# A change to a kernel

A Trainium2 kernel in raw Bass for eight cores. Each change is traced through the code before it is run; then its result is given, and at the end why.

## The inputs

From the reference program:

~~~python
D_MODEL = 1024
BATCH = 8
SEQ = 2048
DEPTH = 1
CHUNK = 64
HEAD_DIM = 64
D_FF = 2816
EPS = 1e-6
NEG_INF = -1e30
H_A = 8
KV_A = 2
G_A = H_A // KV_A
WINDOW_A = 128
BACK_A = WINDOW_A // CHUNK
H_B = 8
BACK_B = 8
REL_CLIP = 128
N_REL = 2 * REL_CLIP + 1
QA = H_A * HEAD_DIM
KVA = KV_A * HEAD_DIM
QB = H_B * HEAD_DIM
D_IN = QA + 2 * KVA + 3 * QB
SPLITS = (QA, QA + KVA, QA + 2 * KVA, QA + 2 * KVA + QB, QA + 2 * KVA + 2 * QB)
D_MIX = QA + QB
N_MOD = 9
kernel_name = "hybrid_chunk_causal_swa_sink_relbias_macaron"
def setup_inputs(seed: int = 0) -> dict:
    key = jax.random.key(seed)
    ks = jax.random.split(key, 32)
    f32 = jnp.float32
    def w(k, shape, fan_in, mult=1.0):
        return jax.random.normal(k, shape, f32) * (mult * fan_in ** -0.5)
    def gain(k, n):
        return 1.0 + 0.05 * jax.random.normal(k, (DEPTH, n), f32)
    def bias(k, n):
        return 0.02 * jax.random.normal(k, (DEPTH, n), f32)
    return {
        "x": jax.random.normal(ks[0], (BATCH, SEQ, D_MODEL), f32),
        "c": jax.random.normal(ks[1], (BATCH, D_MODEL), f32),
        "w_ada": w(ks[2], (DEPTH, D_MODEL, N_MOD * D_MODEL), D_MODEL, 0.3),
        "b_ada": bias(ks[3], N_MOD * D_MODEL),
        "g_pre_ffn1": gain(ks[4], D_MODEL),
        "w_gate1": w(ks[5], (DEPTH, D_MODEL, D_FF), D_MODEL),
        "w_up1": w(ks[6], (DEPTH, D_MODEL, D_FF), D_MODEL),
        "w_down1": w(ks[7], (DEPTH, D_FF, D_MODEL), D_FF),
        "g_post_ffn1": gain(ks[8], D_MODEL),
        "g_pre_mix": gain(ks[9], D_MODEL),
        "w_in": w(ks[10], (DEPTH, D_MODEL, D_IN), D_MODEL),
        "b_in": bias(ks[11], D_IN),
        "sinks_a": jax.random.normal(ks[12], (DEPTH, H_A), f32),
        "rel_bias_b": 0.5 * jax.random.normal(ks[13], (DEPTH, H_B, N_REL), f32),
        "g_grp_a": gain(ks[14], QA),
        "g_grp_b": gain(ks[15], QB),
        "w_out": w(ks[16], (DEPTH, D_MIX, D_MODEL), D_MIX),
        "b_out": bias(ks[17], D_MODEL),
        "g_post_mix": gain(ks[18], D_MODEL),
        "g_pre_ffn2": gain(ks[19], D_MODEL),
        "w_gate2": w(ks[20], (DEPTH, D_MODEL, D_FF), D_MODEL),
        "w_up2": w(ks[21], (DEPTH, D_MODEL, D_FF), D_MODEL),
        "w_down2": w(ks[22], (DEPTH, D_FF, D_MODEL), D_FF),
        "g_post_ffn2": gain(ks[23], D_MODEL),
    }
~~~

## The kernel

This version passes the check below. Parts that the changes do not touch are left out, as marked.

~~~python
import numpy as np
from contextlib import ExitStack
import concourse.bass as bass
import concourse.mybir as mybir
from concourse.bass_utils import run_bass_kernel_spmd
F32 = mybir.dt.float32
BF16 = mybir.dt.bfloat16
AF = mybir.ActivationFunctionType
ALU = mybir.AluOpType
D = 1024
SEQ = 2048
DFF = 2816
NJ = DFF // 128
TPH = 8
NSLOT = 3
NFIRST = 7
# ... lines 17 to 22 stand in the diff
        self.cnt = {}
        self.last_w = {}
        self.readers = {}
# ... lines 26 to 31 stand in the diff
        if cur:
            self.reg_prev[region] = dict(cur)
            self.reg_cur[region] = {}
    def _need(self, eng, ev, needs):
        key, val = ev
        if self.known[eng].get(key, 0) >= val:
# ... lines 38 to 44 stand in the diff
            ev = self.last_w.get(r)
            if ev is not None:
                if eng == 'pe' and ev[0] == own:
                    continue
                self._need(eng, ev, needs)
        strict = eng != 'pe'
        for w in writes:
            ev = self.last_w.get(w)
# ... lines 53 to 84 left out
    idx = []
# ... lines 86 to 91 left out
    return np.array(idx, dtype=np.int64)
# ... lines 93 to 100 left out
    for ko, koff in enumerate((-1, 0)):
# ... lines 102 to 114 left out
def build_nc(stage=3, dbg=False):
    nc = bass.Bass("TRN2", target_bir_lowering=False)
    def din(name, shape, dt=F32):
        return nc.dram_tensor(name, list(shape), dt, kind="ExternalInput")
# ... lines 119 to 140 left out
    def sb(name, shape, dt):
        return es.enter_context(nc.sbuf_tensor(name, list(shape), dt))
    X = sb("X", [128, TPH, D], F32)
    HT = sb("HT", [128, 8, 1024], BF16)
    R1 = sb("R1", [128, 11264], F32)
    R2 = sb("R2", [128, 11264], F32)
# ... lines 147 to 151 left out
    GG = sb("GG", [128, 1024], F32)
# ... lines 153 to 155 left out
    XH = sb("XH", [128, 2, 1024], F32)
# ... lines 157 to 170 left out
    ST = sb("ST", [128, 128], F32)
    BHL = sb("BHL", [128, 1664], BF16)
    ONES = sb("ONES", [128, 128], BF16)
    PSALL = es.enter_context(nc.psum_tensor("psall", [128, 8, 512], F32))
# ... lines 175 to 193 left out
    QAT = R2b[:, 0:4096].rearrange("p (g t) -> p g t", t=1024)
    QBT = R2b[:, 4096:8192].rearrange("p (g t) -> p g t", t=1024)
    KBT = R2b[:, 8192:12288].rearrange("p (g t) -> p g t", t=1024)
    KAT = R2b[:, 12288:13312]
    VA = R2b[:, 13312:14352].rearrange("p (t e) -> p t e", e=130)
    VB = R2b[:, 14352:18512].rearrange("p (t e) -> p t e", e=520)
    NPT = 6
# ... lines 201 to 203 left out
    S = Sched()
# ... lines 205 to 212 left out
    ring_state = {'issued': 0, 'cycle': 0}
# ... lines 214 to 234 left out
    def ring_keys(i):
        assert ring_state['issued'] > i, (i, ring_state)
        return [("ring", ring_slot[i])] + slot_keys(ring_slot[i])
    def ring_release(i):
        ring_free[ring_slot[i]] = True
        ring_pump()
# ... lines 241 to 252 left out
    def plan_half(hf):
        plan = {}
        def add(tag, item, slot=None):
            plan[tag] = len(ring_items)
            ring_items.append(item)
            if slot is None:
                slot = ring_state['cycle']
                ring_state['cycle'] = (slot + 1) % NSLOT
            ring_slot.append(slot)
        def ada(i, hh, slot=None):
            add(("ada", i, hh), full(wada_d[2 * i + hh]), slot)
        for g in range(11):
            if hf == 0 and g in (8, 9):
                for n in ((0, 1) if g == 8 else (2, 3, 4, 5)):
                    ada(2 + n // 2, n % 2, 8 + n % 2)
            add(("gu", 0, g), full(wgu_d[0][g]), g if hf == 0 and 3 <= g < 8 else None)
# ... lines 269 to 275 stand in the diff
            add(("gu", 1, g), full(wgu_d[1][g]))
        for g in range(NFIRST):
            add(("gu", 1, g + 11), full(wgu_d[1][g]))
        if hf == 0:
            for n in range(4):
                r = (TPH + 2 * n) * 128
                add(("xp", n), xpair(x_d[r:r + 256, :].rearrange("(a p) d -> p a d", p=128)))
        return plan
    plans = [plan_half(0), plan_half(1)]
    def ps_key(i):
        return ("ps", i)
    def dma_sp(out, in_, writes, reads=(), ch=None, regions=()):
        S.op('sp', lambda e: e.dma_start(out=out, in_=in_), reads=reads, writes=writes,
             dma=ch, regions=regions)
    def x_load(t, r0, reads=()):
# ... lines 291 to 297 left out
        for n, (i, hh) in enumerate(((1, 0), (1, 1), (0, 0), (0, 1))):
# ... lines 299 to 337 left out
        for i, (dst, src, key) in enumerate(((MASK, maskB_d, ("qbp", 1)),
                                             (EB[:].rearrange("p a h q -> p (a h q)"), rbT_d, ("eb",)),
                                             (EA[:].rearrange("p a h q -> p (a h q)"), biasA_d, ("ea",)))):
# ... lines 341 to 347 left out
        bank = 7
        def fn(e):
            ins = None
            for cc in range(4):
                for k in range(8):
                    ins = e.matmul(PS[bank][:, cc:cc + 1], lhsT=lhs[:, k, cc * 128:(cc + 1) * 128],
                                   rhs=SC[:, k:k + 1], start=(k == 0), stop=(k == 7))
            return ins
# ... lines 356 to 361 left out
        idx = plans[0][("ada", i, hh)]
# ... lines 363 to 381 left out
    XBUF = [(XHB[:, 0, 0:1024], [("xh", 0)]), (XHB[:, 1, 0:1024], [("xh", 1)]),
            (YB[:], [("yb", 0), ("yb", 1)]), (SG1B, [("sg", 1)])]
    def rstd_act(c, c3):
        c2 = newst(1)
        S.op('act', lambda e: e.activation(out=ST[:, c2:c2 + 1], in_=ST[:, c:c + 1], func=AF.Sqrt, bias=EPSC[:, 0:1], scale=1.0),
             reads=[("st", c), ("epsc",)], writes=[("st", c2)])
        S.op('dve', lambda e: e.reciprocal(out=ST[:, c3:c3 + 1], in_=ST[:, c2:c2 + 1]),
             reads=[("st", c2)], writes=[("st", c3)])
    def rstd(c, c3, n=1):
# ... lines 391 to 397 stand in the diff
        front_scale(src, keys, xb, front_square(src, keys, root or rstd))
    def front_square(src, keys, root=rstd):
# ... lines 400 to 422 stand in the diff
        def fn(e):
            ins = None
            for k in range(8):
                bk, c0 = where(k)
# ... lines 427 to 433 stand in the diff
                     [("HT", t, k)], bk != bank)
    def start_block(s):
        for t in range(4):
            src, skeys = XBUF[t]
            front(X[:, t, :], [("X", t)], t, rstd_act)
            def fn(e, t=t, src=src):
                ins = None
                for k in range(8):
                    ins = e.transpose(out=PSB[:, k // 2, (k % 2) * 512 + t * 128:(k % 2) * 512 + (t + 1) * 128],
                                      in_=src[:, k * 128:(k + 1) * 128], identity=IDENTB[:])
                return ins
            S.op('pe', fn, reads=skeys + [("identb",)], writes=[ps_key(b) for b in range(4)])
    def start_block_evac(s):
        for k in range(8):
            mod_evac(s, k, HT[:, k, 0:512], PSB[:, k // 2, (k % 2) * 512:(k % 2) * 512 + 512], ps_key(k // 2),
# ... lines 449 to 471 stand in the diff
            if hf == 0:
                x_load(t, (TPH + t) * 128)
    def gu_order(n):
        o = [(g, jj, 0) for g in range(n) for jj in range(2)] + [(g, jj, 1) for g in range(n) for jj in range(2)]
        return o + [(g, jj, tb) for g in range(n, 11) for jj in range(2) for tb in range(2)]
# ... lines 477 to 479 left out
    def gu_phase(hf, f, order, hooks, after_g, wd_at):
        plan = plans[hf]
# ... lines 482 to 488 left out
        last = {}
        for i, (g, jj, tb) in enumerate(order):
            last[g] = i
        for i, (g, jj, tb) in enumerate(order):
# ... lines 493 to 501 left out
            def fn(e, rb=rb, jj=jj, tb=tb, bG=bG, bU=bU):
                ins = None
                for k in range(8):
                    e.matmul(PS[bG][:], lhsT=rb[:, k, jj * 128:(jj + 1) * 128],
                             rhs=HT[:, k, tb * 512:(tb + 1) * 512], start=(k == 0), stop=(k == 7))
                for k in range(8):
                    ins = e.matmul(PS[bU][:], lhsT=rb[:, k, 256 + jj * 128:256 + (jj + 1) * 128],
                                   rhs=HT[:, k, tb * 512:(tb + 1) * 512], start=(k == 0), stop=(k == 7))
                return ins
# ... lines 511 to 531 left out
                        def fn(e, t=t, hh=hh, bk=bk, g=g):
                            ins = None
                            for j in (2 * g, 2 * g + 1):
                                ins = e.matmul(PS[bk][:], lhsT=AT[:, t // 4, j, (t % 4) * 128:(t % 4 + 1) * 128],
                                               rhs=WD[:, j, hh * 512:(hh + 1) * 512], start=(j == 0), stop=(j == NJ - 1))
                            return ins
# ... lines 538 to 540 left out
                def fn(e, t=t, hh=hh, bk=bk):
                    ins = None
                    for j in range(NJ):
                        ins = e.matmul(PS[bk][:], lhsT=AT[:, t // 4, j, (t % 4) * 128:(t % 4 + 1) * 128],
                                       rhs=WD[:, j, hh * 512:(hh + 1) * 512], start=(j == 0), stop=(j == NJ - 1))
                    return ins
# ... lines 547 to 551 left out
    def mixer(hf):
        plan = plans[hf]
# ... lines 554 to 568 left out
        def proj_T(tag, g, dst3, gi, bcol, name, tb, bank):
            idx = plan[tag]
            slot = ring_slot[idx]
            def fn(e):
                ins = None
                for k in range(8):
                    ins = e.matmul(PS[bank][:], lhsT=RING[:, slot, k, g * 128:(g + 1) * 128],
# ... lines 576 to 582 stand in the diff
            idx = plan[tag]
            slot = ring_slot[idx]
            def fn(e):
                for k in range(8):
                    e.matmul(PS[bank][:], lhsT=HT[:, k, t * 128:(t + 1) * 128], rhs=RING[:, slot, k, 0:512],
# ... lines 588 to 594 stand in the diff
        def proj_VA(tag, t, bank):
            idx = plan[tag]
            slot = ring_slot[idx]
            def fn(e):
                for k in range(8):
                    e.matmul(PS[bank][:, 0:128], lhsT=HT[:, k, t * 128:(t + 1) * 128],
# ... lines 601 to 607 stand in the diff
        for v in (R2b[:, 18512:21584], QPX[:]):
            S.op('pool', (lambda e, v=v: e.memset(v, 0.0)), writes=[("qap", 0), ("qap", 1), ("qbp", 0), ("qbp", 1)],
                 regions=("R2",))
        S.op('pool', lambda e: e.memset(VA.rearrange("p t (h e) -> p t h e", e=65)[:, :, :, 64:65], 1.0),
             writes=[("vaones",)], regions=("R2",))
# ... lines 613 to 625 stand in the diff
                if tag == ("win", 1) and g == 2:
# ... lines 627 to 650 stand in the diff
                    ins = e.matmul(PS[bank][:], lhsT=RING[:, slot, k, part * 256 + jj * 128:part * 256 + (jj + 1) * 128],
# ... lines 652 to 658 stand in the diff
                S.op('dve', lambda e: e.scalar_tensor_tensor(out=SG[:, 1, :], in0=SG[:, 1, :], scalar=1.0, in1=PS[bank][:],
                                                             op0=ALU.add, op1=ALU.mult),
                     reads=[("sg", 1), ps_key(bank)], writes=[("sg", 1)])
            else:
                S.op('dve', lambda e: e.scalar_tensor_tensor(out=AT[:, 0, j, :], in0=SG[:, 1, :], scalar=0.5,
                                                             in1=PS[bank][:], op0=ALU.mult, op1=ALU.mult),
# ... lines 665 to 700 stand in the diff
            koA = [ko for ko in (-1, 0) if M + ko >= 0]
            koB = [ko for ko in (-4, -3, -2, -1, 0) if M + ko >= 0]
            lst = [("A", kv, ko) for kv in range(2) for ko in koA] + [("B", quad, ko) for ko in koB for quad in range(2)]
            for x, (kind, a, ko) in enumerate(lst):
                units.append((m, kind, a, ko, x, len(lst)))
        NU = len(units)
        SBANKS = (0, 1, 5)
        tyB = {0: 0, -1: 1, -2: 2, -3: 2, -4: 3}
        def kv_src(m, koff):
            mk = m + koff
            if mk >= 0:
                ka = KAT[:, mk * 128:(mk + 1) * 128]
                kb = lambda j: KBT[:, j, mk * 128:(mk + 1) * 128]
                kk = [("KAT", None, mk // 4)], [("KBT", j, mk // 4) for j in range(4)], [("VA", mk), ("vaones",)], [("VB", mk), ("vbones",)]
# ... lines 715 to 718 left out
            return ka, kb, VAP[:, pk, :], VBP[:, pk, :], [[("kvp", i)] for i in range(4)]
        def pads(m):
            qb_ = m % 2
            tl = slice(m * 128, (m + 1) * 128)
            qbv = QBP[qb_].rearrange("p (j r) q -> p j r q", r=2)
# ... lines 724 to 732 stand in the diff
            qb_ = m % 2
            sb_ = SBANKS[u % 3]
            pi = u % NPT
            if kind == "A":
                def fn(e):
                    e.matmul(PS[sb_][:], lhsT=IDENTB[:], rhs=EA[:, ko + 1, a * 4:(a + 1) * 4, :].rearrange("p h q -> p (h q)"),
                             start=True, stop=False)
                    return e.matmul(PS[sb_][:], lhsT=ka, rhs=QAP[qb_][:, a, :, :].rearrange("p g q -> p (g q)"),
                                    start=False, stop=True)
                rd = kk[0] + [("qap", qb_), ("ea",), ("identb",)]
            else:
                def fn(e):
                    ins = e.matmul(PS[sb_][:], lhsT=IDENTB[:],
                                   rhs=EB[:, tyB[ko], a * 4:(a + 1) * 4, :].rearrange("p h q -> p (h q)"),
                                   start=True, stop=False)
                    for jj in range(2):
                        j = a * 2 + jj
                        ins = e.matmul(PS[sb_][:, jj * 256:(jj + 1) * 256], lhsT=kb(j),
                                       rhs=QBP[qb_][:, 2 * j:2 * j + 2, :].rearrange("p h q -> p (h q)"),
# ... lines 752 to 758 stand in the diff
                pads(m + 1)
        started = set()
        def oslot(i, m):
            bank = 2 + i // 7
            first = (m, bank) not in started
            started.add((m, bank))
            return bank, (i % 7) * 65, first
        def pv_unit(u):
            m, kind, a, ko, x, n = units[u]
            ka, kb, va, vb, kk = kv_src(m, ko)
            pi = u % NPT
            slots = [oslot((8 if kind == "B" else 0) + 4 * a + i, m) for i in range(4)]
            def fn(e):
                ins = None
                for i in range(4):
                    bk, c, st_ = slots[i]
                    rhs = va[:, a * 65:(a + 1) * 65] if kind == "A" else vb[:, (4 * a + i) * 65:(4 * a + i + 1) * 65]
                    ins = e.matmul(PS[bk][:, c:c + 65], lhsT=PT[pi][:, i * 128:(i + 1) * 128], rhs=rhs, start=st_,
# ... lines 777 to 783 stand in the diff
            c = newst(16)
            stk = lambda c0, n: [("st", c0 + i) for i in range(n)]
            packs = ((2, 0, 7), (3, 7, 7), (4, 14, 2))
            for bk_, i0, nh in packs:
# ... lines 788 to 806 stand in the diff
            for grp in range(2):
# ... lines 808 to 814 stand in the diff
        def o_scale(m, v):
            yb = m % 2
            c5 = v["o"]
            for grp in range(2):
                S.op('dve', (lambda e, grp=grp: e.tensor_scalar(out=YB[:, grp * 512:(grp + 1) * 512],
# ... lines 820 to 840 stand in the diff
                def fn2(e, hh=hh):
                    for k in range(8):
                        e.matmul(PS[6 + hh][:], lhsT=HT[:, k, m * 128:(m + 1) * 128], rhs=WOUT[:, hh, k, :],
                                 start=(k == 0), stop=False)
# ... lines 845 to 977 stand in the diff
        load_gg(2)
        o = [(g, jj, 1) for g in range(NFIRST, NFIRST + 3) for jj in range(2)]
        o += [(10, jj, tb) for jj in range(2) for tb in range(2)]
        return o + [(g + 11, jj, 1) for g in range(NFIRST) for jj in range(2)]
    def save_kv():
        for i, (dst, src, keys) in enumerate((
                (KAP[:], KAT[:, 512:1024], [("KAT", None, 1)]),
                (KBP[:], KBT[:, :, 512:1024], [("KBT", j, 1) for j in range(4)]),
                (VAP[:], VA[:, 4:8, :], [("VA", t) for t in range(4, 8)] + [("vaones",)]),
                (VBP[:], VB[:, 4:8, :], [("VB", t) for t in range(4, 8)] + [("vbones",)]))):
            dma_sp(dst, src, [("kvp", i)], reads=keys, ch=("kv", i), regions=("R2",))
# ... lines 989 to 1044 left out
    for n, (i, hh) in enumerate(((1, 0), (1, 1), (0, 0), (0, 1))):
        ada_mm(ADAB[n][0], [("adab", n)] + ADAB[n][1], i, hh)
        if n == 1:
            make_gmod(0)
    ring_free[8] = ring_free[9] = True
    ring_pump()
    start_block_evac(0)
    first_tiles()
# ... lines 1053 to 1059 stand in the diff
        rest = mixer(hf)
        gu_phase(hf, 1, rest, {}, {}, wd_late)
        down_final(hf)
        if hf == 0:
            load_gg(0)
    sem_keys = sorted(S.cnt.keys(), key=str)
# ... lines 1066 to 1068 left out
    def run_engine(e, name):
        for needs, fn, key, inc in S.ops[name]:
# ... lines 1071 to 1073 left out
            ins.then_inc(sems[key], inc)
# ... lines 1075 to 1107 left out
        idx = np.clip(q_ - s_ - koff * 128, -128, 128) + 128
# ... lines 1109 to 1149 left out
~~~

## The check

Each version is built for the chip and then run in the instruction-level simulator with its race detector on. The run must end, and the outputs must be finite and agree with the reference within bounds. A version can fail by a data race, a semaphore race, a deadlock, NaN or inf, wrong values, a read of memory that it has not written, or a refusal by the build. The simulator fills memory that was never written with NaN and refuses most reads of bytes that still belong to an earlier tile.

## Change 1, to the kernel above

~~~diff
--- before.py
+++ after.py
@@ -17,6 +17,8 @@
 EPS = 1e-6
 NEGM = -30000.0
 ENGS = ('pe', 'act', 'dve', 'pool', 'sp')
+EST = {'pe': 0.2, 'act': 0.62, 'dve': 0.68, 'pool': 0.6, 'sp': 0.1}
+LAT = 0.2
 class Sched:
     def __init__(self):
         self.ops = {e: [] for e in ENGS}
@@ -26,6 +28,40 @@
         self.known = {e: {} for e in ENGS}
         self.reg_prev = {}
         self.reg_cur = {}
+        self.restart()
+    def restart(self):
+        self.t = {e: 0.0 for e in ENGS}
+        self.tdma = 0.0
+        self.tw = {}
+        self.tr = {}
+    def avail(self, eng, reads, writes):
+        t = 0.0
+        for k in list(reads) + list(writes):
+            e, f = self.tw.get(k, (eng, 0.0))
+            t = max(t, f + (0.0 if e == eng else LAT))
+        for k in writes:
+            for e, f in self.tr.get(k, {}).items():
+                t = max(t, f + (0.0 if e == eng else LAT))
+        return t
+    def model(self, eng, reads, writes, dma, cost):
+        t0 = max(self.t[eng], self.avail(eng, reads, writes))
+        if dma is None:
+            end = t0 + (EST[eng] if cost is None else cost)
+            self.t[eng] = end
+        else:
+            self.t[eng] = t0 + 0.6
+            if eng == 'pool':
+                self.tdma = max(self.tdma, t0) + (6.0 if cost is None else cost)
+                end = self.tdma + 2.0
+            else:
+                end = t0 + 4.0
+            eng = 'dma'
+        for k in writes:
+            self.tw[k] = (eng, end)
+            self.tr[k] = {}
+        for k in reads:
+            d = self.tr.setdefault(k, {})
+            d[eng] = max(d.get(eng, 0.0), end)
     def phase(self, region):
         prev = self.reg_prev.setdefault(region, {})
         cur = self.reg_cur.setdefault(region, {})
@@ -38,7 +74,8 @@
             return
         if needs.get(key, 0) < val:
             needs[key] = val
-    def op(self, eng, fn, reads=(), writes=(), dma=None, regions=()):
+    def op(self, eng, fn, reads=(), writes=(), dma=None, regions=(), cost=None):
+        self.model(eng, reads, writes, dma, cost)
         needs = {}
         own = ('E', eng)
         for r in reads:
@@ -269,7 +306,7 @@
         if hf == 0:
             for n in range(8):
                 ada(5 + n // 2, n % 2)
-        for tag, i in ((("win", 3, 0), 3), (("win", 4, 0), 4), (("win", 0), 0), (("win", 1), 1), (("win", 2), 2),
+        for tag, i in ((("win", 4, 0), 4), (("win", 3, 0), 3), (("win", 0), 0), (("win", 1), 1), (("win", 2), 2),
                        (("win", 4, 1), 4), (("win", 3, 1), 3)):
             add(tag, part256(win4_d) if i == 4 else full(win_d[i]))
         for g in range(11):
@@ -391,7 +428,7 @@
         k0 = [("st", c + i) for i in range(n)]
         k1 = [("st", c3 + i) for i in range(n)]
         S.op('pool', lambda e: e.tensor_scalar(out=ST[:, c3:c3 + n], in0=ST[:, c:c + n], scalar1=EPS, scalar2=None, op0=ALU.add),
-             reads=k0, writes=k1)
+             reads=k0, writes=k1, cost=0.35)
         S.op('pool', lambda e: e.tensor_tensor(out=ST[:, c3:c3 + n], in0=ST[:, c3:c3 + n], in1=NHALF[:, 0:n], op=ALU.pow),
              reads=k1 + [("nhalf",)], writes=k1)
     def front(src, keys, xb, root=None):
@@ -400,23 +437,23 @@
         c = newst(1)
         c3 = newst(1)
         S.op('act', lambda e: e.activation(out=JNK[:], in_=src, func=AF.Square, scale=1.0 / 32, accum_out=ST[:, c:c + 1]),
-             reads=keys, writes=[("sg", 0), ("st", c)])
+             reads=keys, writes=[("sg", 0), ("st", c)], cost=1.25)
         root(c, c3)
         return c3
     def front_scale(src, keys, xb, c3):
         dst, dkeys = XBUF[xb]
         S.op('dve', lambda e: e.tensor_scalar(out=dst, in0=src, scalar1=ST[:, c3:c3 + 1], scalar2=None, op0=ALU.mult),
-             reads=keys + [("st", c3)], writes=dkeys)
+             reads=keys + [("st", c3)], writes=dkeys, cost=0.7)
     def mod_evac(s, k, dst, psrc, pkey, wkeys, on_act):
         rd = [pkey, ("gmod", s), ("modt", 3 * s, 0), ("modt", 3 * s, 1)]
         sh = MODT[:, 3 * s * 8 + k:3 * s * 8 + k + 1]
         if on_act:
             S.op('act', lambda e: e.activation(out=dst, in_=psrc, func=AF.Identity, bias=sh, scale=GMOD[:, s, k:k + 1]),
-                 reads=rd, writes=wkeys)
+                 reads=rd, writes=wkeys, cost=0.38)
         else:
             S.op('dve', lambda e: e.tensor_scalar(out=dst, in0=psrc, scalar1=GMOD[:, s, k:k + 1], scalar2=sh,
                                                   op0=ALU.mult, op1=ALU.add),
-                 reads=rd, writes=wkeys)
+                 reads=rd, writes=wkeys, cost=0.28)
     def back(s, t, xb, bank, split=True):
         src, skeys = XBUF[xb]
         where = lambda k: (bank + 1, (k - 4) * 128) if split and k >= 4 else (bank, k * 128)
@@ -427,7 +464,7 @@
                 ins = e.transpose(out=PSB[:, bk, c0:c0 + 128], in_=src[:, k * 128:(k + 1) * 128],
                                   identity=IDENTB[:])
             return ins
-        S.op('pe', fn, reads=skeys + [("identb",)], writes=[ps_key(bank)] + ([ps_key(bank + 1)] if split else []))
+        S.op('pe', fn, reads=skeys + [("identb",)], writes=[ps_key(bank)] + ([ps_key(bank + 1)] if split else []), cost=0.65)
         for k in range(8):
             bk, c0 = where(k)
             mod_evac(s, k, HT[:, k, t * 128:(t + 1) * 128], PSB[:, bk, c0:c0 + 128], ps_key(bk),
@@ -449,23 +486,28 @@
                      [("HT", t, k) for t in range(4)], (k // 2) % 2 == 1)
     def postnorm_residual(t, b0, b1, final, hf):
         assert b1 == b0 + 1
-        post_add(t, b0, b1, final, hf, post_square(b0, b1))
+        c3 = post_square(b0, b1)
+        post_gate(t, b0, b1)
+        post_add(t, final, hf, c3)
     def post_square(b0, b1):
         c = newst(1)
         c3 = newst(1)
         S.op('act', lambda e: e.activation(out=JNK.rearrange("p (a b) -> p a b", a=2), in_=PSALL[:, b0:b0 + 2, :],
                                            func=AF.Square, scale=1.0 / 32, accum_out=ST[:, c:c + 1]),
-             reads=[ps_key(b0), ps_key(b1)], writes=[("sg", 0), ("st", c)])
+             reads=[ps_key(b0), ps_key(b1)], writes=[("sg", 0), ("st", c)], cost=1.25)
         rstd(c, c3)
         return c3
-    def post_add(t, b0, b1, final, hf, c3):
+    def post_gate(t, b0, b1):
+        xb = t % 2
+        S.op('dve', lambda e: e.tensor_tensor(
+            out=XH[:, xb, :].rearrange("p (a b) -> p a b", a=2), in0=PSALL[:, b0:b0 + 2, :],
+            in1=GG[:].rearrange("p (a b) -> p a b", a=2), op=ALU.mult),
+            reads=[ps_key(b0), ps_key(b1), ("gg",)], writes=[("xh", xb)], cost=1.25)
+    def post_add(t, final, hf, c3):
         xb = t % 2
         S.op('dve', lambda e: e.scalar_tensor_tensor(
-            out=XH[:, xb, :].rearrange("p (a b) -> p a b", a=2), in0=PSALL[:, b0:b0 + 2, :], scalar=ST[:, c3:c3 + 1],
-            in1=GG[:].rearrange("p (a b) -> p a b", a=2), op0=ALU.mult, op1=ALU.mult),
-            reads=[ps_key(b0), ps_key(b1), ("st", c3), ("gg",)], writes=[("xh", xb)])
-        S.op('dve', lambda e: e.tensor_tensor(out=X[:, t, :], in0=X[:, t, :], in1=XH[:, xb, :], op=ALU.add),
-             reads=[("X", t), ("xh", xb)], writes=[("X", t)])
+            out=X[:, t, :], in0=XH[:, xb, :], scalar=ST[:, c3:c3 + 1], in1=X[:, t, :], op0=ALU.mult, op1=ALU.add),
+            reads=[("X", t), ("xh", xb), ("st", c3)], writes=[("X", t)], cost=1.25)
         if final:
             r0 = (hf * TPH + t) * 128
             dma_sp(out_d[r0:r0 + 128, :], X[:, t, :], writes=[], reads=[("X", t)], ch=("o", t))
@@ -576,7 +618,7 @@
                                    rhs=HT[:, k, tb * 512:(tb + 1) * 512], start=(k == 0), stop=(k == 7))
                 return ins
             S.op('pe', fn, reads=ring_keys(idx) + [("HT", tb * 4 + tt, k) for tt in range(4) for k in range(8)],
-                 writes=[ps_key(bank)])
+                 writes=[ps_key(bank)], cost=1.73)
             dst = dst3[:, gi, tb * 512:(tb + 1) * 512] if gi is not None else dst3[:, tb * 512:(tb + 1) * 512]
             evac_T(dst, bank, bcol, (name, gi, tb))
         def proj_V(tag, t, bank):
@@ -588,7 +630,7 @@
                              start=(k == 0), stop=False)
                 return e.matmul(PS[bank][:], lhsT=ONES[:, :], rhs=BHL[:, 0:512], start=False, stop=True)
             S.op('pe', fn, reads=ring_keys(idx) + [("HT", t, k) for k in range(8)] + [("ones",), ("bhi",), ("blo",)],
-                 writes=[ps_key(bank)])
+                 writes=[ps_key(bank)], cost=1.95)
             S.op('act', lambda e: e.copy(out=VB[:, t, :].rearrange("p (h e) -> p h e", e=65)[:, :, 0:64],
                                          in_=PS[bank][:].rearrange("p (h d) -> p h d", d=64)),
                  reads=[ps_key(bank)], writes=[("VB", t)], regions=("R2",))
@@ -601,7 +643,7 @@
                              rhs=RING[:, slot, k, 128:256], start=(k == 0), stop=False)
                 return e.matmul(PS[bank][:, 0:128], lhsT=ONES[:, :], rhs=BHL[:, 512:640], start=False, stop=True)
             S.op('pe', fn, reads=ring_keys(idx) + [("HT", t, k) for k in range(8)] + [("ones",), ("bhi",), ("blo",)],
-                 writes=[ps_key(bank)])
+                 writes=[ps_key(bank)], cost=0.6)
             S.op('dve', lambda e: e.tensor_copy(out=VA[:, t, :].rearrange("p (h e) -> p h e", e=65)[:, :, 0:64],
                                                 in_=PS[bank][:, 0:128].rearrange("p (h d) -> p h d", d=64)),
                  reads=[ps_key(bank)], writes=[("VA", t)], regions=("R2",))
@@ -613,13 +655,13 @@
         S.op('pool', lambda e: e.memset(VB.rearrange("p t (h e) -> p t h e", e=65)[:, :, :, 64:65], 1.0),
              writes=[("vbones",)], regions=("R2",))
         trio = ((("win", 0), QAT, 48, "QAT"), (("win", 1), QBT, 52, "QBT"), (("win", 2), KBT, 56, "KBT"))
-        for t in range(4):
-            proj_V(("win", 3, 0), t, t)
-        ring_release(plan[("win", 3, 0)])
         proj_T(("win", 4, 0), 0, KAT, None, 60, "KAT", 0, 0)
         for t in range(4):
             proj_VA(("win", 4, 0), t, 1 + t % 3)
         ring_release(plan[("win", 4, 0)])
+        for t in range(4):
+            proj_V(("win", 3, 0), t, t)
+        ring_release(plan[("win", 3, 0)])
         n = 0
         for tag, dst3, b0, name in trio:
             for g in range(4):
@@ -627,24 +669,15 @@
                     back(1, 7, 1, 4)
                 proj_T(tag, g, dst3, g, b0 + g, name, 0, n % 4)
                 n += 1
+        S.restart()
         for hh in range(2):
             S.op('pool', (lambda e, hh=hh: e.dma_start(out=WOUT[:, hh, :, :], in_=wout_d[hh])),
                  writes=[("wo", hh)], dma=("wo", hh), regions=("R1hi",))
-        gb = [1]
-        def nb():
-            gb[0] ^= 1
-            return 6 + gb[0]
-        late = []
-        def cb():
-            if not late:
-                return nb()
-            late.append(late.pop(0))
-            return late[-1]
-        def gu_chunk(g, jj, part):
+        cbanks = [6, 7]
+        def gu_chunk(g, jj, part, bank):
             idx = plan[("gu", 1, g)]
             slot = ring_slot[idx]
             j = g * 2 + jj
-            bank = cb()
             def fn(e):
                 ins = None
                 for k in range(8):
@@ -652,7 +685,7 @@
                                    rhs=HT[:, k, 0:512], start=(k == 0), stop=(k == 7))
                 return ins
             S.op('pe', fn, reads=ring_keys(idx) + [("HT", tt, k) for tt in range(4) for k in range(8)],
-                 writes=[ps_key(bank)])
+                 writes=[ps_key(bank)], cost=1.73)
             if part == 0:
                 S.op('act', lambda e: e.activation(out=SG[:, 1, :], in_=PS[bank][:], func=AF.Tanh, scale=0.5),
                      reads=[ps_key(bank)], writes=[("sg", 1)])
@@ -665,36 +698,28 @@
                      reads=[("sg", 1), ps_key(bank)], writes=[("AT", j, 0)], regions=("R1lo",))
                 if jj == 1 and g < NFIRST:
                     ring_release(idx)
+        def ht_keys(ts):
+            return [("HT", t, k) for t in ts for k in range(8)]
         early = []
         for tag, dst3, b0, name in trio:
             for g in range(4):
-                early.append(lambda tag=tag, dst3=dst3, b0=b0, name=name, g=g:
-                             proj_T(tag, g, dst3, g, b0 + g, name, 1, nb()))
-            early.append((lambda tag=tag: ring_release(plan[tag]), None))
-        early.append(lambda: proj_T(("win", 4, 1), 0, KAT, None, 60, "KAT", 1, nb()))
+                early.append((plan[tag], ht_keys(range(4, 8)), lambda bank, tag=tag, dst3=dst3, b0=b0, name=name, g=g:
+                              proj_T(tag, g, dst3, g, b0 + g, name, 1, bank)))
+            early.append((None, None, lambda tag=tag: ring_release(plan[tag])))
+        early.append((plan[("win", 4, 1)], ht_keys(range(4, 8)),
+                      lambda bank: proj_T(("win", 4, 1), 0, KAT, None, 60, "KAT", 1, bank)))
         for t in range(4, TPH):
-            early.append(lambda t=t: proj_VA(("win", 4, 1), t, nb()))
-        early.append((lambda: ring_release(plan[("win", 4, 1)]), None))
-        early.append(lambda: proj_V(("win", 3, 1), 4, nb()))
-        mid = [(lambda t=t: proj_V(("win", 3, 1), t, nb())) for t in range(5, TPH)]
-        mid.append((lambda: ring_release(plan[("win", 3, 1)]), None))
-        gus = [(lambda: S.phase("R1lo"), None)]
+            early.append((plan[("win", 4, 1)], ht_keys([t]), lambda bank, t=t: proj_VA(("win", 4, 1), t, bank)))
+        early.append((None, None, lambda: ring_release(plan[("win", 4, 1)])))
+        early.append((plan[("win", 3, 1)], ht_keys([4]), lambda bank: proj_V(("win", 3, 1), 4, bank)))
+        mid = [(plan[("win", 3, 1)], ht_keys([t]), lambda bank, t=t: proj_V(("win", 3, 1), t, bank)) for t in range(5, TPH)]
+        mid.append((None, None, lambda: ring_release(plan[("win", 3, 1)])))
+        gus = [(None, None, lambda: S.phase("R1lo"))]
         for g in range(NFIRST + 3):
             for jj in range(2):
                 for part in range(2):
-                    gus.append(lambda g=g, jj=jj, part=part: gu_chunk(g, jj, part))
-        count = lambda lst: sum(1 for c in lst if not isinstance(c, tuple))
-        def run_chunks(lst, n):
-            done = 0
-            while lst:
-                if isinstance(lst[0], tuple):
-                    lst.pop(0)[0]()
-                    continue
-                if done >= n:
-                    return done
-                lst.pop(0)()
-                done += 1
-            return done
+                    gus.append((plan[("gu", 1, g)], ht_keys(range(4)),
+                                lambda bank, g=g, jj=jj, part=part: gu_chunk(g, jj, part, bank)))
         units = []
         for m in range(TPH):
             M = hf * TPH + m
@@ -724,9 +749,18 @@
             for r in range(2):
                 rows = slice(r * 64, r * 64 + 64)
                 S.op('dve', (lambda e, r=r, rows=rows: e.tensor_copy(out=QAP[qb_][rows, r, :, :], in_=QAT[rows, :, tl])),
-                     reads=[("QAT", g, m // 4) for g in range(4)], writes=[("qap", qb_)], regions=("R2",))
+                     reads=[("QAT", g, m // 4) for g in range(4)], writes=[("qap", qb_)], regions=("R2",), cost=0.27)
                 S.op('dve', (lambda e, r=r, rows=rows: e.tensor_copy(out=qbv[rows, :, r, :], in_=QBT[rows, :, tl])),
-                     reads=[("QBT", g, m // 4) for g in range(4)], writes=[("qbp", qb_)], regions=("R2",))
+                     reads=[("QBT", g, m // 4) for g in range(4)], writes=[("qbp", qb_)], regions=("R2",), cost=0.27)
+        def s_deps(u):
+            m, kind, a, ko, x, n = units[u]
+            kk = kv_src(m, ko)[4]
+            return kk[0 if kind == "A" else 1] + [("qap" if kind == "A" else "qbp", m % 2)], [ps_key(SBANKS[u % 3])]
+        def pv_deps(u):
+            m, kind, a, ko, x, n = units[u]
+            kk = kv_src(m, ko)[4]
+            h0 = (8 if kind == "B" else 0) + 4 * a
+            return kk[2 if kind == "A" else 3] + [("pt", u % NPT)], [ps_key(2 + i // 7) for i in (h0, h0 + 3)]
         def s_unit(u):
             m, kind, a, ko, x, n = units[u]
             ka, kb, va, vb, kk = kv_src(m, ko)
@@ -752,7 +786,7 @@
                                        start=False, stop=(jj == 1))
                     return ins
                 rd = kk[1] + [("qbp", qb_), ("eb",), ("identb",)]
-            S.op('pe', fn, reads=rd, writes=[ps_key(sb_)], regions=("R2",))
+            S.op('pe', fn, reads=rd, writes=[ps_key(sb_)], regions=("R2",), cost=0.45)
             S.op('act', lambda e: e.activation(out=PT[pi], in_=PS[sb_][:], func=AF.Exp, scale=0.125),
                  reads=[ps_key(sb_)], writes=[("pt", pi)], regions=("R1hi",))
             if x == n // 2 and m + 1 < TPH and m != 3:
@@ -777,7 +811,7 @@
                                    stop=False, skip_group_check=True)
                 return ins
             S.op('pe', fn, reads=[("pt", pi)] + kk[2 if kind == "A" else 3], writes=[ps_key(b) for b in sorted(set(s_[0] for s_ in slots))],
-                 regions=("R1hi", "R2"))
+                 regions=("R1hi", "R2"), cost=0.44)
             return x == n - 1
         def finalize(m):
             yb = m % 2
@@ -788,19 +822,19 @@
                 ov = PS[bk_][:, 0:nh * 65].rearrange("p (h e) -> p h e", e=65)
                 S.op('dve', (lambda e, ov=ov, i0=i0, nh=nh: e.tensor_copy(
                     out=ST[:, c + i0:c + i0 + nh], in_=ov[:, :, 64:65].rearrange("p h e -> p (h e)"))),
-                    reads=[ps_key(bk_)], writes=stk(c + i0, nh))
+                    reads=[ps_key(bk_)], writes=stk(c + i0, nh), cost=0.18)
             S.op('dve', lambda e: e.tensor_tensor(out=ST[:, c:c + 8], in0=ST[:, c:c + 8], in1=EXPS[:, 0:8], op=ALU.add),
-                 reads=stk(c, 8) + [("exps",)], writes=stk(c, 8))
+                 reads=stk(c, 8) + [("exps",)], writes=stk(c, 8), cost=0.18)
             c2 = newst(16)
             S.op('dve', lambda e: e.reciprocal(out=ST[:, c2:c2 + 16], in_=ST[:, c:c + 16]),
-                 reads=stk(c, 16), writes=stk(c2, 16))
+                 reads=stk(c, 16), writes=stk(c2, 16), cost=0.26)
             for bk_, i0, nh in packs:
                 ov = PS[bk_][:, 0:nh * 65].rearrange("p (h e) -> p h e", e=65)
                 dst = XH[:, yb, i0 * 64:(i0 + nh) * 64].rearrange("p (h d) -> p h d", d=64)
                 S.op('dve', (lambda e, ov=ov, dst=dst, i0=i0, nh=nh: e.tensor_tensor(
                     out=dst, in0=ov[:, :, 0:64],
                     in1=ST[:, c2 + i0:c2 + i0 + nh].unsqueeze(2).broadcast_to([128, nh, 64]), op=ALU.mult)),
-                    reads=[ps_key(bk_)] + stk(c2 + i0, nh), writes=[("xh", yb)])
+                    reads=[ps_key(bk_)] + stk(c2 + i0, nh), writes=[("xh", yb)], cost=0.68 if nh == 7 else 0.25)
         def o_norm(m, v):
             yb = m % 2
             c3 = newst(2)
@@ -808,7 +842,7 @@
                 S.op('act', (lambda e, grp=grp: e.activation(out=JNK[:, 0:512], in_=XH[:, yb, grp * 512:(grp + 1) * 512],
                                                              func=AF.Square, scale=512.0 ** -0.5,
                                                              accum_out=ST[:, c3 + grp:c3 + grp + 1])),
-                     reads=[("xh", yb)], writes=[("sg", 0), ("st", c3 + grp)])
+                     reads=[("xh", yb)], writes=[("sg", 0), ("st", c3 + grp)], cost=0.85)
             c5 = newst(2)
             rstd(c3, c5, 2)
             v["o"] = c5
@@ -820,21 +854,20 @@
                                                                 in0=XH[:, yb, grp * 512:(grp + 1) * 512],
                                                                 scalar1=ST[:, c5 + grp:c5 + grp + 1], scalar2=None,
                                                                 op0=ALU.mult)),
-                     reads=[("xh", yb), ("st", c5 + grp)], writes=[("yb", grp)])
-        def tail_a(m):
-            bank = nb()
+                     reads=[("xh", yb), ("st", c5 + grp)], writes=[("yb", grp)], cost=0.5)
+        def tail_a(m, bank):
             def fn(e):
                 ins = None
                 for k in range(8):
                     ins = e.transpose(out=PSB[:, bank, k * 128:(k + 1) * 128],
                                       in_=YB[:, k * 128:(k + 1) * 128], identity=IDENTB[:])
                 return ins
-            S.op('pe', fn, reads=[("yb", 0), ("yb", 1), ("identb",)], writes=[ps_key(bank)])
+            S.op('pe', fn, reads=[("yb", 0), ("yb", 1), ("identb",)], writes=[ps_key(bank)], cost=0.65)
             S.op('dve', lambda e: e.tensor_tensor(
                 out=HT[:, :, m * 128:(m + 1) * 128],
                 in0=PSB[:, bank, :].rearrange("p (k t) -> p k t", t=128),
                 in1=COLB[:, 61:69].unsqueeze(2).broadcast_to([128, 8, 128]), op=ALU.mult),
-                reads=[ps_key(bank), ("colb",)], writes=[("HT", m, kk) for kk in range(8)])
+                reads=[ps_key(bank), ("colb",)], writes=[("HT", m, kk) for kk in range(8)], cost=1.25)
         def tail_b(m):
             hold[0] = True
             for hh in range(2):
@@ -845,133 +878,136 @@
                     return e.matmul(PS[6 + hh][:], lhsT=ONES[:, :], rhs=BHL[:, 640 + hh * 512:640 + (hh + 1) * 512],
                                     start=False, stop=True)
                 S.op('pe', fn2, reads=[("wo", hh)] + [("HT", m, k) for k in range(8)] + [("ones",), ("bhi",), ("blo",)],
-                     writes=[ps_key(6 + hh)], regions=("R1hi",))
+                     writes=[ps_key(6 + hh)], regions=("R1hi",), cost=1.95)
         def back2(m):
-            gb[0] = 1
             back(2, m, m % 2, 6)
         chains = {}
         hold = [False]
-        vt = [0.0]
+        late = [False]
+        wdq = [0]
+        ready = set()
+        def first_free(banks):
+            return min(banks, key=lambda b: S.avail('pe', [], [ps_key(b)]))
         def chain(m):
             v = {}
+            stk = lambda: [("st", v["o"] + i) for i in range(2)]
+            fx = [("X", m)]
+            xh = [("xh", m % 2)]
+            bb = [ps_key(6), ps_key(7)]
             def sq():
                 v["p"] = post_square(6, 7)
-            def post():
+            def gate():
+                post_gate(m, 6, 7)
                 hold[0] = False
-                post_add(m, 6, 7, False, hf, v["p"])
             def fsq():
-                v["f"] = front_square(X[:, m, :], [("X", m)])
-            steps = [(2.5, 0, False, lambda: o_norm(m, v)), (2.5, 0, False, lambda: o_scale(m, v)),
-                     (1.0, 0.6, True, lambda: tail_a(m)), (1.8, 3.9, True, lambda: tail_b(m)), (0.5, 0, False, sq),
-                     (2.5, 0, False, post), (3.0, 0, False, fsq),
-                     (2.5, 0, False, lambda: front_scale(X[:, m, :], [("X", m)], m % 2, v["f"])),
-                     (1.2, 0.6, True, lambda: back2(m))]
-            chains[m] = [steps, vt[0] + steps[0][0]]
+                v["f"] = front_square(X[:, m, :], fx)
+            chains[m] = [
+                ('act', lambda: (xh, [("sg", 0)]), lambda: o_norm(m, v)),
+                ('dve', lambda: (stk(), [("yb", 0), ("yb", 1)]), lambda: o_scale(m, v)),
+                ('pe', lambda: ([("yb", 0), ("yb", 1)], [ps_key(first_free((6, 7)))]), lambda: tail_a(m, first_free((6, 7)))),
+                ('pe', lambda: ([("HT", m, 0)], bb), lambda: tail_b(m)),
+                ('act', lambda: (bb, [("sg", 0)]), sq),
+                ('dve', lambda: (bb, xh), gate),
+                ('dve', lambda: ([("st", v["p"])] + xh, fx), lambda: post_add(m, False, hf, v["p"])),
+                ('act', lambda: (fx, [("sg", 0)]), fsq),
+                ('dve', lambda: ([("st", v["f"])], xh), lambda: front_scale(X[:, m, :], fx, m % 2, v["f"])),
+                ('pe', lambda: (xh, bb), lambda: back2(m))]
+        def can_run(m):
+            steps = chains[m]
+            if steps[0][0] == 'pe' and hold[0]:
+                return False
+            return m - 1 not in chains or len(chains[m - 1]) <= len(steps) - 2
         def run_step(m):
-            steps = chains[m][0]
-            dt, cost, bank, fn = steps.pop(0)
-            if bank:
-                assert not hold[0]
-            fn()
-            vt[0] += cost
-            if steps:
-                chains[m][1] = vt[0] + steps[0][0]
-            else:
+            chains[m].pop(0)[2]()
+            if not chains[m]:
                 del chains[m]
-                ready[m] = vt[0]
-        def can_run(m):
-            steps = chains[m][0]
-            if steps[0][2] and hold[0]:
-                return False
-            return m - 1 not in chains or len(chains[m - 1][0]) <= len(steps) - 2
-        def run_due(force=None):
+                ready.add(m)
+        def step_time(m):
+            eng, deps, fn = chains[m][0]
+            return S.avail(eng, *deps())
+        def run_due():
             for m in sorted(chains):
-                while m in chains and vt[0] >= chains[m][1] and can_run(m):
+                while m in chains and can_run(m) and chains[m][0][0] != 'pe':
+                    if step_time(m) > max(S.t[chains[m][0][0]], S.t['pe']) + 0.05:
+                        break
                     run_step(m)
-            if force is not None:
-                while any(m <= force for m in chains):
-                    todo = [m for m in sorted(chains) if can_run(m)]
-                    run_step(todo[0])
+        def source(u):
+            for lst, ok in ((early, True), (mid, True), (gus, 3 in ready)):
+                if not ok:
+                    return None
+                while lst and lst[0][0] is None:
+                    lst.pop(0)[2]()
+                if lst:
+                    return lst
+            return None
         def chunk(lst):
-            if hold[0] and not late:
-                return 0
-            n = run_chunks(lst, 1)
-            vt[0] += 1.72 * n
-            if late:
-                wdq[0] += n
+            idx, keys, fn = lst.pop(0)
+            fn(first_free(cbanks))
+            while lst and lst[0][0] is None:
+                lst.pop(0)[2]()
+            if late[0]:
+                wdq[0] += 1
                 if wdq[0] % 2 == 0 and wdq[0] <= 16:
                     wd_piece(1, wdq[0] // 2 - 1)
-            return n
-        wdq = [0]
-        ready = {}
+        def finish_until(mm):
+            while any(m <= mm for m in chains):
+                run_step([m for m in sorted(chains) if can_run(m)][0])
         pend = []
         first = {}
         for x, un in enumerate(units):
             first.setdefault(un[0], x)
-        n1 = count(early)
-        n2 = count(mid)
-        ngu = 4 * NFIRST - 4
-        done = [0, 0, 0]
-        boost = [0]
-        wd_done = [False]
         pads(0)
+        pads4 = False
         u = 0
-        gstart = None
         while u < NU or pend or chains:
+            run_due()
             m = units[u][0] if u < NU else TPH
-            if u < NU:
-                if m == 4 and u == first[4]:
-                    while early:
-                        if not chunk(early):
-                            vt[0] += 1.0
-                        run_due()
-                    pads(4)
-                if m == 5 and u == first[5]:
-                    while mid:
-                        if not chunk(mid):
-                            vt[0] += 1.0
-                        run_due()
-                s_unit(u)
-                pend.append(u)
-                vt[0] += 0.45
-            if m < 4:
-                while done[0] < n1 * (u + 1) / first[4] and chunk(early):
-                    done[0] += 1
-            elif m == 4:
-                while done[1] < n2 * (u + 1 - first[4]) / (first[5] - first[4]) and chunk(mid):
-                    done[1] += 1
-            elif 3 in ready:
-                if gstart is None:
-                    gstart = u
-                want = ngu * (u + 1 - gstart) / (NU - gstart) if u < NU else done[2] + 1
-                while done[2] < want and chunk(gus):
-                    done[2] += 1
-            keep = 0 if u >= NU else (5 if boost[0] > 0 else 3)
-            boost[0] -= 1
-            while len(pend) > keep:
-                w = pend.pop(0)
-                last = pv_unit(w)
-                vt[0] += 0.25
-                if last:
-                    mm = units[w][0]
-                    run_due(mm - 2)
-                    finalize(mm)
-                    chain(mm)
-                    boost[0] = 4
-                    break
-            if u >= NU and not pend and not wd_done[0]:
-                wd_done[0] = True
-                late.extend((0, 1, 5, 2, 3, 4))
+            if not pads4 and not early and u >= first[3]:
+                pads4 = True
+                pads(4)
+            if u >= NU and not pend and not late[0]:
+                late[0] = True
                 S.phase("R2")
-            if u == NU:
-                vt[0] += 0.3
-            run_due()
-            if hf == 0 and m == 5 and u == first[5]:
-                save_kv()
-            if u < NU:
+                cbanks[:] = [0, 1, 5, 2, 3, 4]
+            cand = []
+            for c in sorted(chains):
+                if can_run(c) and chains[c][0][0] == 'pe':
+                    cand.append((step_time(c), 0, lambda c=c: run_step(c)))
+            if pend:
+                def pv():
+                    w = pend.pop(0)
+                    if pv_unit(w):
+                        mm = units[w][0]
+                        finish_until(mm - 2)
+                        finalize(mm)
+                        chain(mm)
+                cand.append((S.avail('pe', *pv_deps(pend[0])), 1, pv))
+            blocked = (m == 4 and early) or (m == 5 and (early or mid))
+            if u < NU and len(pend) < NPT and not blocked:
+                def su():
+                    s_unit(u)
+                    pend.append(u)
+                cand.append((S.avail('pe', *s_deps(u)), 2, su))
+            lst = source(u)
+            if lst and (late[0] or not hold[0]) and ring_state['issued'] > lst[0][0]:
+                t = S.avail('pe', ring_keys(lst[0][0]) + lst[0][1], [ps_key(first_free(cbanks))])
+                few = lst is gus and len(gus) <= 16 and u < NU
+                cand.append((t + (0.8 if few else 0.0), 3, lambda: chunk(lst)))
+            if not cand:
+                todo = [c for c in sorted(chains) if can_run(c)]
+                run_step(min(todo, key=step_time))
+                continue
+            now = S.t['pe'] + 0.1
+            go = min(cand, key=lambda c: (max(c[0], now), c[1]))
+            go[2]()
+            if go[1] == 2:
                 u += 1
-        while chunk(gus):
-            pass
+                if hf == 0 and u < NU and units[u][0] == 5 and u == first[5]:
+                    save_kv()
+        lst = source(u)
+        while lst:
+            chunk(lst)
+            lst = source(u)
         for q in range(wdq[0] // 2, 8):
             wd_piece(1, q)
         S.phase("R1hi")
@@ -1053,7 +1089,7 @@
     for hf in range(2):
         if hf == 0:
             gu_phase(0, 0, gu_order(7), hooks_first(), {10: [load_tables]},
-                     {6: [10], 7: [0, 1, 2], 8: [3, 4, 5, 6], 9: [7, 8, 9]})
+                     {5: [10, 0], 6: [1, 2, 3], 7: [4, 5, 6, 7], 8: [8, 9]})
         else:
             gu_phase(1, 0, gu_order(2), {1: [lambda: back(0, 7, 3, 6)]}, {}, wd_plain)
         down_mix(hf)
~~~

### Trace

1. The hunks in order.
- `EST`, `LAT`, `restart`, `avail`, `model`, `cost=`: a Python time model; no instruction, semaphore or key.
- `plan_half`: ring order of `("win", 4, 0)` and `("win", 3, 0)` swapped; ring slots shift.
- `cost=` on many ops: emission order only.
- `post_gate` / `post_add`: `XH = PSUM * GG`, then `X = XH * rstd + X`; keys `xh`, `X`, `st`, two banks.
- `mixer` start: `proj_T`/`proj_VA` on win 4 before `proj_V` on win 3; banks 0 to 3.
- `cbanks`, chunks take a bank from `first_free`; banks 6, 7, later 0, 1, 5, 2, 3, 4.
- `s_deps`, `pv_deps`: estimates.
- `tail_a(m, bank)`, ten-step `chain`, `hold` released in `gate`.
- Main loop: greedy choice among chain step, `pv`, `su`, chunk; `len(pend) < NPT`; `pads(4)`, `save_kv`, `S.phase("R2")` moved.
- `wd_at` table of the first `gu_phase`: WD pieces earlier.

2. `Sched.op` derives waits from `last_w` and readers in emission order. Hardware order therefore follows the keys, and a changed emission order can give stale or overwritten values where a shared buffer is rewritten before its reader is emitted. That is tested below for most of the shared buffers.

3. Ring swap. Consumption is now win4,0, release, win3,0, release, then win 0, 1, 2, which is the plan order. With `NSLOT = 3`, win 0, 1, 2 are issued after the two releases. The chunk candidate tests `ring_state['issued'] > lst[0][0]`; win4,1 needs the slot of win 0, released by the marker after its fourth chunk. For `gus`, g up to 9 is used; releases happen for `g < NFIRST` (0 to 6), which lets 7, 8, 9 be issued. `ring_keys` never asserts.

4. `post_gate` operands: `tensor_tensor` with one PSUM input `PSALL[:, b0:b0 + 2, :]` [128, 2, 512] and `GG` in SBUF; the Trainium skill, "PSUM — Partial Sum Buffer", allows one PSUM tensor input on VectorE. `post_add` has two SBUF inputs and a pointer scalar, all from partition 0. The product is (P·GG)·rstd + X against (P·rstd)·GG + X, fp32 rounding apart.

5. Does `post_gate` collide with `post_square`? Both read banks b0, b1: ScalarE in `post_square`, VectorE in `post_gate`. The old DVE op listed `("st", c3)` among its reads, which chained it behind the ACT Square through `rstd`. The new list is `[ps_key(b0), ps_key(b1), ("gg",)]`, writes `("xh", xb)`. The printed reads loop of `op` waits only on `last_w.get(r)`, the PE matmul. The Square writes `("sg", 0)` and `("st", c)`, neither touched by `post_gate`. So both wait for the same PE increment and nothing printed orders them against each other.

6. The same PSUM page states that a ScalarE read and a VectorE read of one bank and quadrant at once raise `PSUM_COLLISION`, reads against reads included. Lines 53 to 84, which hold the rest of `Sched.op`, are left out, so a special rule that serialises readers of a `ps` key cannot be confirmed. Evidence in the printed code: `mod_evac(..., bk != bank)` and `(k // 2) % 2 == 1` split ACT and DVE by bank, showing the hazard was steered around by hand. In `gu_chunk` part 0, the ACT Tanh and the DVE op read one bank but are ordered by `("sg", 1)`. No printed place in the old code has two engines reading one bank unordered. In `postnorm_residual` the two ops are emitted back to back on every tile, from `down_mix(0)` on: the wait that was removed is the one that kept them apart.

7. `hold`. `tail_b` sets it; PE chain steps and chunks on 6, 7 are barred until `gate` has been emitted, after `sq`. A later writer of bank 6 waits on both readers by the write-after-read keys. Late chunks use 0, 1, 5, 2, 3, 4 only after `not pend`, so every `finalize` is already emitted. With `hold` true the holding chain's next step is `sq` or `gate`, non-PE; its predecessor has two fewer steps left and may sit at a PE step only as `back2` (1 left) against 6 or 5 left, which satisfies `can_run`. No Python stall.

8. `XH` slot `m % 2`. `finalize(mm)` runs after `finish_until(mm - 2)`, so chain mm−2 has emitted `back2`. Within a chain: `o_scale` reads XH, `gate` rewrites, `post_add` reads, `front_scale` writes `XHB`, all under `("xh", m % 2)`. `YB`: `o_scale(m)` has 9 steps left and needs m−1 at 7 or fewer, so `tail_a(m-1)` is emitted first.

9. PT and PV banks. `len(pend) < NPT` gives at most 6 outstanding units on `u % 6`, all distinct slots. `finalize(mm)` is emitted inside the `pv` of the last unit, before any PV of mm+1 restarts banks 2 to 4.

10. `pads(4)` writes pad buffer 0 when `u >= first[3]`, so all `s_unit` of m = 2 are emitted, and `early` is empty so QAT/QBT block 1 is written. At m = 4 `blocked` holds while `early` is non-empty; the flag is tested at loop top before `su`. `pads(5)` in `s_unit` writes buffer 1 at m = 4, after m = 3.

11. HT overwrite. `tail_a(4)` rewrites HT tile 4, needing chain 4, created after m = 4 units, with `early` empty; `mid` reads tiles 5 to 7 and m = 5 is blocked until `mid` is empty. `gus` waits for `3 in ready`, and chains end in order.

12. `save_kv` fires once `u` becomes `first[5]`, possibly with `mid` unfinished? `blocked` stops `su` at m = 5, but `u` reaches `first[5]` by the last `su` of m = 4, which is not blocked by `mid`. `su` has priority 2 over chunk 3, and m = 4 has 14 units, fed as PT slots free. If chunks for VB 5 to 7 remain, the DMA copies `VB[:, 4:8, :]` before they are written. The old code drained `mid` first. For hf = 0 those R2 bytes hold earlier data (WD or unwritten), with readers tracked by key, so half 1 would read wrong V. `mid` has only 3 chunks; exp at 0.62 per unit against PE 0.89 per unit (0.45 + 0.44) means PE candidates are often ready, but reaching m = 4 already required `early` empty, drained either by gaps or by the block. If drained by the block, `mid` is likely left behind. PE work per tile leaves few gaps, and 18 chunks in `early` must go in m = 0 to 3; this fault is possible, decided by the model's times.

13. `wd_at`: the pieces 0 to 10 are all present once. The aliasing of WD with ring slots 3 to 7 lies in omitted lines.

14. Weighing. Step 5 removes an ordering between an ACT and a DVE read of the same two banks, met first in `down_mix(0)` on every tile; it is a bank conflict unless unseen lines serialise PSUM readers. Step 12 is later and only possible, giving wrong values. The forecast is a PSUM bank conflict at `post_gate` against `post_square`.

Verdict before the run: it fails with a data race (chance of passing: 36 in 100).

### Result

The version failed with a data race.

~~~text
PsumBankConflict: PSUM bank conflict (core 0): DVE READ(psall) and the earlier Activation READ(psall) both use PSUM bank 0, partitions 0-31, and nothing orders them: the earlier instruction is Activation instruction #83 and engine DVE is only synchronized with Activation instructions through #82.
Prior Instruction I-8903 : ACT Activation out=[dt.bfloat16@SG_set:[[2048, 128], [1, 1024]], dt.float32@ST_set+24:[[128, 128], [1, 1]]] in=[dt.float32@psall_set:[[4096, 128], [1, 1024]], 0, 0.03125, 0] func=ActivationFunctionType.Square  update:S[s72]++1
Current Instruction I-10797 : DVE TensorTensor out=[dt.float32@XH_set:[[2048, 128], [1, 1024]]] in=[dt.float32@psall_set:[[4096, 128], [1, 1024]], dt.float32@GG_set:[[1024, 128], [1, 1024]]] op=AluOpType.mult  update:S[s73]++1
~~~

## Trying a fix

Step 5 found it: I-8903 is `post_square`'s Activation Square (#83), I-10797 `post_gate`'s DVE multiply, synchronized only through #82; both read PSUM bank 0. `post_gate` lost `("st", c3)`. A repair must order it behind the Square alone: a key per bank pair, covering both callers, leaves `rstd` out.

~~~diff
--- before.py
+++ after.py
@@ -495,5 +495,5 @@
         S.op('act', lambda e: e.activation(out=JNK.rearrange("p (a b) -> p a b", a=2), in_=PSALL[:, b0:b0 + 2, :],
                                            func=AF.Square, scale=1.0 / 32, accum_out=ST[:, c:c + 1]),
-             reads=[ps_key(b0), ps_key(b1)], writes=[("sg", 0), ("st", c)], cost=1.25)
+             reads=[ps_key(b0), ps_key(b1)], writes=[("sg", 0), ("st", c), ("sq", b0)], cost=1.25)
         rstd(c, c3)
         return c3
@@ -503,5 +503,5 @@
             out=XH[:, xb, :].rearrange("p (a b) -> p a b", a=2), in0=PSALL[:, b0:b0 + 2, :],
             in1=GG[:].rearrange("p (a b) -> p a b", a=2), op=ALU.mult),
-            reads=[ps_key(b0), ps_key(b1), ("gg",)], writes=[("xh", xb)], cost=1.25)
+            reads=[ps_key(b0), ps_key(b1), ("gg",), ("sq", b0)], writes=[("xh", xb)], cost=1.25)
     def post_add(t, final, hf, c3):
         xb = t % 2
~~~

Both callers emit the Square before the gate, so `last_w[("sq", b0)]` gives DVE a wait on that Square; the next Square on the pair already follows a new matmul. No buffer or cycle is added. The main risk is a fault hidden behind this one: `save_kv` emitted with `mid` unfinished, as step 12 says, or unseen WD aliasing. Three `mid` chunks against fourteen units at m = 4 make the first less likely. Chance of passing: 77 in 100.

The patched version passed the check.

The run confirms that one key per bank pair removes the reported conflict, which was on bank 0, and no conflict is reported at the `chain` caller on banks 6 and 7 either; the patched version was not run on a chip. The patch cures the fault and gives up only the overlap of Square and gate on the same banks, leaving `post_gate` free of `rstd`. The estimate of the gate step in `chain`, `(bb, xh)`, still omits `("sq", 6)`, so it can place the gate too early; the emitted wait is unaffected. The "must" in the try is too strong: a wait on `("st", c3)` would also keep the two reads apart, but it would put `rstd` back in front of the gate.

## Why change 1 failed

The rule is from the Trainium skill, "PSUM — Partial Sum Buffer": two engines on one bank and quadrant at once collide, reads against reads included. Where the two reads overlap on a chip, that page reports `PSUM_COLLISION`, status 1004 and mostly wrong data for colliding readers. Before the change, the DVE read of PSUM also needed the `rstd` result, which came from the Square; the split moved that operand to `post_add`, which reads no PSUM.

The trace in hindsight. The forecast was right. Steps 5 and 6 decided it; step 6 rested partly on left-out lines of `Sched.op`, and the failing result settles that none serialises PSUM readers here.

Step 3 is false in "win 0, 1, 2 are issued after the two releases": with three slots, win 0 takes the third slot beside win4,0 and win3,0, so only win 1 and win 2 need those two releases; the forecast does not rest on it.

Step 12's second fault, `save_kv` before `mid` is drained, was not settled by the failing run. The patched version keeps that code and passed, so the fault did not show there; no printed line makes `save_kv` wait for `mid`, so the order rests on the model's times. Its "earlier data" in R2 was a guess. Step 13's word on the aliasing rested on left-out lines, as did the placing of the first meeting in `down_mix(0)` by steps 6 and 14.

To carry over. When an op that reads PSUM is split or loses a scalar operand, list the waits that left with the dropped key, and check that reads of one bank and quadrant by ScalarE and VectorE are still ordered; a scheduler that orders reads only after writes leaves them free.
